# A change to a kernel

A Trainium2 kernel in Tile. Each change is traced through the code before it is run; then its result is given, and at the end why.

## The inputs

From the reference program:

~~~python
D_MODEL = 1024
BATCH = 1
SEQ = 256
DEPTH = 2
DEC_BATCH = 8
DEC_SEQ = 1
PAST_LEN = 2048
PAGE_SIZE = 128
N_EVEN = (DEPTH + 1) // 2
N_ODD = DEPTH // 2
D_FF = 2816
NORM_EPS = 1e-6
Q_BLOCK = 128
NEG_INF = -1e30
GDN_HEADS = 4
GDN_DK = 128
GDN_DV = 128
GDN_QK = GDN_HEADS * GDN_DK
GDN_VW = GDN_HEADS * GDN_DV
GDN_CONV_DIM = 2 * GDN_QK + GDN_VW
CONV_W = 4
GDN_CHUNK = 64
DIFF_HEADS = 4
DIFF_DQK = 64
DIFF_DV = 2 * DIFF_DQK
DIFF_QK = DIFF_HEADS * 2 * DIFF_DQK
DIFF_VW = DIFF_HEADS * DIFF_DV
DIFF_EPS = 1e-5
EVEN_IN = GDN_CONV_DIM + GDN_VW + 2 * GDN_HEADS + 2 * DIFF_QK + DIFF_VW
EVEN_OUT = GDN_VW + DIFF_VW
MLA_HEADS = 8
MLA_NOPE = 128
MLA_ROPE = 64
MLA_V = 128
Q_LORA = 384
KV_LORA = 256
ROPE_THETA = 10000.0
MLA_IN = Q_LORA + KV_LORA + MLA_ROPE
MLA_OUT = MLA_HEADS * MLA_V
MLA_SCALE = (MLA_NOPE + MLA_ROPE) ** -0.5
kernel_name = 'hybrid_gdn_diff_mla_macaron_step'
~~~

The reference program's inputs, by name, type and shape:

~~~text
x_prompt: float32 [1, 256, 1024]
x_sample: float32 [8, 1, 1024]
state_gdn_conv: float32 [1, 8, 3, 1536]
state_gdn_rec: float32 [1, 8, 4, 128, 128]
cache_diff_k: float32 [1, 160, 128, 8, 64]
cache_diff_v: float32 [1, 160, 128, 4, 128]
cache_mla_ckv: float32 [1, 160, 128, 256]
cache_mla_kpe: float32 [1, 160, 128, 64]
page_table: int32 [8, 16]
ffn_norm: float32 [2, 2, 1024]
mix_norm: float32 [2, 1024]
ffn_w_gate: float32 [2, 2, 1024, 2816]
ffn_w_up: float32 [2, 2, 1024, 2816]
ffn_w_down: float32 [2, 2, 2816, 1024]
even_w_in: float32 [1, 1024, 3592]
gdn_conv_w: float32 [1, 4, 1536]
gdn_a_log: float32 [1, 4]
gdn_dt_bias: float32 [1, 4]
gdn_norm: float32 [1, 128]
diff_lambda: float32 [1, 4, 64]
diff_subln: float32 [1, 128]
even_w_out: float32 [1, 1024, 1024]
mla_w_in: float32 [1, 1024, 704]
mla_q_norm: float32 [1, 384]
mla_w_uq: float32 [1, 384, 1536]
mla_kv_norm: float32 [1, 256]
mla_w_ukv: float32 [1, 256, 2048]
mla_w_out: float32 [1, 1024, 1024]
final_norm: float32 [1024]
~~~

## The kernel

This version passes the check below. Parts that the changes do not touch are left out, as marked.

~~~python
import math
from contextlib import ExitStack
import numpy as np
import concourse.bass as bass
import concourse.tile as tile
from concourse import mybir
from concourse._compat import with_exitstack
F32 = mybir.dt.float32
F32R = mybir.dt.float32r
BF16 = mybir.dt.bfloat16
I32 = mybir.dt.int32
AF = mybir.ActivationFunctionType
OP = mybir.AluOpType
AX = mybir.AxisListType
D = 1024
KD = 8
NP = 256
NS = 8
NT = NP + NS
FF = 2816
MF = FF // 128
NEG = -1e30
EPS = 1e-6
PAST = 2048
LAM_INIT = 0.8 - 0.6 * math.exp(-0.3 * 0)
MLA_SCALE = (128 + 64) ** -0.5
MAGIC = float(0x5F3759DF)
N_RAW = 2
BONUS = 150.0
# ... lines 30 to 36 stand in the diff
    p = np.arange(128)
    j64 = np.arange(64)
    cols, off = [], {}
    def add(name, a):
        a = np.asarray(a, np.float32).reshape(128, -1)
        off[name] = (sum(c.shape[1] for c in cols), a.shape[1])
        cols.append(a)
    same = (p[:, None] // 64) == (p[None, :] // 64)
    add("tri", same & (p[:, None] <= p[None, :]))
    add("bones", same)
    add("par", np.stack([p < 64, p >= 64], 1))
    q = p % 64
    r32 = np.arange(32)
    add("E", q[:, None] == j64[None, :])
    add("MI", q[:, None] <= j64[None, :])
    add("M1T", (q[:, None] // 2 == j64[None, :] // 2) & (q[:, None] % 2 == 0) & (j64[None, :] % 2 == 1))
    for s in (2, 4, 8, 16, 32):
        add(f"M{s}", (q[:, None] // (2 * s) == j64[None, :] // (2 * s)) & ((q[:, None] // s) % 2 == 1)
            & ((j64[None, :] // s) % 2 == 0))
    add("causal", np.concatenate([np.zeros((128, 128)), np.where(p[None, :] <= p[:, None], 0.0, NEG)], 1))
    add("mapsel", np.stack([(np.arange(8)[None, :] == 2 * h + (p[:, None] >= 64)) for h in range(4)], 1))
    add("maskH", np.where(p[None, :] % 8 == p[:, None] % 8, 0.0, NEG))
    add("selH", p[None, :] % 8 == p[:, None] % 8)
    add("selhM", (p[:, None] % 32 < 8) & ((p[:, None] % 32) // 2 == np.arange(4)[None, :]))
    add("odd", np.stack([p % 2 == 0, p % 2 == 1], 1))
    add("oh", np.broadcast_to(np.arange(63)[None, :] == 31, (128, 63)))
    add("h4", p[:, None] % 4 == np.arange(4)[None, :])
    b = np.arange(64)
    add("selfm", np.where((b[None, :] // 8 == b[None, :] % 8) & (p[:, None] < 8), 0.0, NEG))
    shm = np.arange(128)
    add("hmk", np.broadcast_to(shm % 8 == 2 * (shm // 8 % 4) + shm // 64, (128, 128)))
    add("ohb", p[:, None] == r32[None, :] % 8)
    add("rsel", np.stack([(r32 % 8 == 4 * t + p[:, None] // 32) & (r32 // 8 == p[:, None] % 4) for t in range(2)], 1))
    add("ilo", np.stack([p % 32 // 4 == 1, p % 32 // 4 != 1], 1))
    return np.concatenate(cols, 1), off
def _consts1():
    p = np.arange(128)
    cols, off = [], {}
    def add(name, a):
        a = np.asarray(a, np.float32).reshape(128, -1)
        off[name] = (sum(c.shape[1] for c in cols), a.shape[1])
        cols.append(a)
    inv = np.exp(np.float32(-math.log(10000.0)) * np.arange(0, 64, 2, dtype=np.float32) / np.float32(64)).astype(np.float32)
    pos = np.concatenate([np.arange(NP), np.full(NS, PAST)]).astype(np.float32)
    ang = (pos[None, :] * inv[p % 32][:, None]).astype(np.float32)
    sgn = np.where(p % 64 < 32, -1.0, 1.0)[:, None]
    add("cos", np.cos(ang.astype(np.float64)))
    add("sin", np.sin(ang.astype(np.float64)) * sgn)
    add("causal", np.concatenate([np.zeros((128, 128)), np.where(p[None, :] <= p[:, None], 0.0, NEG)], 1))
    add("maskH", np.where(p[None, :] % 8 == p[:, None] % 8, 0.0, NEG))
    add("selH", p[None, :] % 8 == p[:, None] % 8)
    add("selhM", (p[:, None] % 32) == np.arange(8)[None, :])
    b = np.arange(64)
    add("selfm", np.where((b[None, :] // 8 == b[None, :] % 8) & (p[:, None] < 8), 0.0, NEG))
    return np.concatenate(cols, 1), off
C0, OFF0 = _consts0()
C1, OFF1 = _consts1()
NCST = max(C0.shape[1], C1.shape[1])
VOFF = {}
_n = 0
for _name, _w in (("ffn", 32), ("mix", 16), ("fin", 8), ("cw", 48), ("dtb", 4), ("alog", 4), ("gn", 1),
                  ("sub", 1), ("qn", 3), ("kvn", 2), ("pi", 1)):
# ... lines 99 to 105 stand in the diff
B_UKV = N_BLOCKS - 352 - 176 - 64 - 32
RAW = range(B_UKV, B_UKV + 32)
class Op:
    def __init__(self, seq, thread, eng):
        self.seq, self.thread, self.eng = seq, thread, eng
        self.calls, self.acc = [], []
class Thread:
    def __init__(self, gen, prio, flow=False, bonus=0.0):
        self.gen, self.prio, self.flow, self.bonus = gen, prio, flow, bonus
        self.q = {}
        self.time, self.names, self.end, self.over = 0.0, (), 0.0, False
        self.marks = []
    def pending(self):
        return any(self.q.values())
class Virtual:
    def __init__(self, name, slots):
        self.name, self.slots, self.at, self.over = name, slots, None, False
class Slots:
    SHIFT = 20
    def __init__(self, clk, pool, name, n, shape):
        self.clk = clk
        self.real = [pool.tile(shape, F32, tag=f"{name}{i}", name=f"{name}{i}", bufs=1) for i in range(n)]
        self.owner = [None] * n
    def tile(self, keep=False):
        c, p = self.clk, self.real[0]
        v = Virtual(f"v{len(c.virtual)}", self)
        ap = bass.AP(p.tensor, len(c.virtual) << self.SHIFT, p.ap)
        c.virtual.append(v)
        if not keep and c.cur:
            c.segment.append(v)
        return ap
    def idle(self):
        w = self.clk.waiting
        return [i for i, o in enumerate(self.owner) if o is None or (o.over and not w.get(o.name))]
    def since(self, i, eng):
        o, c = self.owner[i], self.clk
        return c.last_use(c.reg.get(o.name, ()), eng) if o else 0.0
    def first(self, eng):
        return min((self.since(i, eng), i) for i in self.idle())
    def bind(self, v, eng):
        v.at = self.first(eng)[1]
        o = self.owner[v.at]
        self.clk.prev[v.name] = o.name if o else None
        self.owner[v.at] = v
class Clock:
    TOL = 60.0
    AHEAD = 12
    MARGIN = 60.0
    def __init__(self):
        self.free, self.reg, self.prev, self.rings = {}, {}, {}, {}
        self.pipe = self.hw = 0.0
        self.columns = {}
        self.spare = None
        self.seq = 0
        self.cur = self.atom = None
        self.waiting = {}
        self.done = {}
        self.virtual, self.segment = [None], []
    def virt(self, ap):
        return self.virtual[ap.offset >> Slots.SHIFT] if self.tracked(ap) else None
    def real(self, x):
        v = self.virt(x)
# ... lines 168 to 185 left out
            def tile(self, shape, dt, tag="", name="", bufs=bufs):
                t = pool.tile(shape, dt, tag=tag or name, name=name or tag, bufs=bufs)
                ring = clk.rings.setdefault((id(pool), tag or name), [])
                clk.prev[t.tensor.name] = ring[-bufs] if len(ring) >= bufs else None
                ring.append(t.tensor.name)
                return t
# ... lines 192 to 467 left out
def hybrid_trunk_kernel(ctx: ExitStack, tc: tile.TileContext, wall, xT, wba, vecs, cst0, cst1, ident_d, convst,
# ... lines 469 to 475 left out
    sb = clk.pool(ctx.enter_context(tc.tile_pool(name="sb", bufs=1)), 1)
    wp = clk.pool(ctx.enter_context(tc.tile_pool(name="wp", bufs=1)), 1)
    tmp = clk.pool(ctx.enter_context(tc.tile_pool(name="tmp", bufs=1)), 1)
    pp = clk.pool(ctx.enter_context(tc.tile_pool(name="pp", bufs=1, space=bass.MemoryType.PSUM)), 1)
    ctx.enter_context(tc.manual_schedule())
    banks = {t: Slots(clk, pp, "ps_" + t, n, [128, 512]) for t, n in (("pa", 2), ("pc", 1), ("pd", 3))}
    po, pe = (pp.tile([128, 512], F32, tag="ps_" + t, name="ps_" + t, bufs=1) for t in ("po", "pe"))
# ... lines 483 to 487 left out
    def small(name, w, bufs=3):
        return sb.tile([128, w], F32, tag="sm_" + name, name=name, bufs=bufs)
# ... lines 490 to 505 left out
                    self.raw[self.u] = wp.tile([128, 2048], F32, tag="raw", name="raw", bufs=N_RAW)
# ... lines 507 to 601 left out
    pt = sb.tile([128, 8 * NS], I32, name="pt")
# ... lines 603 to 611 left out
        return tuple(sb.tile([128, KD, NT], dt, tag=t, name="w" + t) for t in tags)
# ... lines 613 to 630 left out
    def sum_rows(out, tiles, i=0):
        for j, a in enumerate(tiles):
            mm(out, ones[:, 0:32], a, start=j == 0, stop=j == len(tiles) - 1, tile_position=(0, 32 * i))
    def norm_sums(n, c, scale, eps):
# ... lines 635 to 638 left out
        tr = t1(288, True)
        V.transpose(tr[0:m], nss[0:m])
        yield
        y = rsqrt(tr[0:m].rearrange("p (a b) -> p a b", b=32)[:, :, 0], 9, m)
        free(tr)
# ... lines 644 to 680 left out
    def run(*threads):
        loaders = [x.thread for x in ([LK] if LV is LK else [LK, LV])]
        clk.run([t if isinstance(t, tuple) else (t, False, 0.0) for t in threads], [W.thread] + loaders)
    def wait(*names):
        yield names
# ... lines 686 to 780 left out
    def finish_y():
        s = small("dss", 3, 1)
# ... lines 783 to 803 left out
    ptk = sb.tile([128, 2, 8 * NS], I32, name="ptk")
    class Loader:
        def __init__(self, name, width, index, slots):
            self.name, self.width, self.index = name, width, index
            self.tiles, self.slot, self.free = [], [], []
            self.retired, self.lent = set(), set()
            self.thread = Thread(None, 50)
            self.load(slots)
        def add(self, slots):
            service(self.thread, self.load, slots)
        def load(self, slots):
            self.free += slots
            while self.free and len(self.tiles) < len(self.index):
                slot = self.free.pop(0)
                if isinstance(slot, bass.AP):
                    t = slot
                else:
                    pool, tag, shape = slot
                    self.lent.add(tag)
                    t = pool.tile(shape, F32, tag=tag, name=self.name, bufs=1)
                    if len(shape) > 2:
                        t = t.rearrange("p a b -> p (a b)")
                    t = t[:, 0:self.width]
                src, ix = self.index[len(self.tiles)]
                G.indirect_dma_start(out=t, out_offset=None, in_=src, in_offset=bass.IndirectOffsetOnAxis(ap=ix, axis=0))
                self.tiles.append(t)
                self.slot.append(slot)
                done.add((self.name, len(self.tiles) - 1))
        def release(self, *ns):
            slots = [self.slot[n] for n in ns if not isinstance(self.slot[n], bass.AP)]
            self.lent -= {s[1] for s in slots}
            self.add([s for s in slots if s[1] not in self.retired])
            self.settle()
        def settle(self):
            if self.retired and not self.lent & self.retired:
                clk.done[self.name + " retired"] = 0.0
        def retire(self, tags):
            self.retired.update(tags)
            self.free = [s for s in self.free if isinstance(s, bass.AP) or s[1] not in self.retired]
            self.settle()
        def wait(self, *ns):
            yield tuple((self.name, n) for n in ns)
            yield clk.arrival([self.tiles[n] for n in ns])
    def scores(b, w, load, parts, SM, ready, cc, P, pT):
        n = w.shape[1] // len(parts)
        sp = ps("pc", True)
        for i, part in enumerate(parts):
            yield from load.wait(*part)
            for s in range(n):
                with clk.group():
                    for g in range(4):
                        mm(sp[32 * g:32 * g + 32, 0:128], w[:, n * i + s, :], load.tiles[part[g]][:, s * 128:s * 128 + 128],
                           start=i + s == 0, stop=n * i + s == w.shape[1] - 1, tile_position=(0, 32 * g))
            load.release(*part)
        yield from wait(ready)
        mm(sp[:, 128:136], ident, SM[:, b, :], start=True, stop=True)
        m = small("tm", 1)
        V.tensor_reduce(m, sp[:, 0:136], axis=AX.X, op=OP.max)
        yield
        t = sp[:, 256:384]
        T.transpose(t, m.to_broadcast([128, 128]), ident)
        mk = small("mk", 128, 1)
        V.tensor_tensor(mk, t, cc("maskH"), OP.add)
        M = small("tM", 1)
        V.tensor_reduce(M, mk, axis=AX.X, op=OP.max, negate=True)
        sm = small("tsm", 1)
# ... lines 870 to 876 stand in the diff
    def weigh(o, pT, load, strips, vs, dv):
        w = dv // 4
        for v, tiles in enumerate(strips):
            per = 4 // len(tiles)
            yield from load.wait(*tiles)
            with clk.group():
                if v == 3:
                    for j in range(4):
                        mm(o[32 * j:32 * j + 8, w * j:w * j + w], pT[0:8, 128:136], vs[0:8, w * j:w * j + w], start=False, stop=False,
                           tile_position=(0, 32 * j))
                for j in range(4):
                    mm(o[32 * j:32 * j + 8, 0:dv], pT[:, 32 * j + 8 * v:32 * j + 8 * v + 8],
                       load.tiles[tiles[j // per]][:, j % per * dv:(j % per + 1) * dv],
                       start=v == 0, stop=v == 3, tile_position=(0, 32 * j))
            load.release(*tiles)
    Q.dma_start(o_convold, convraw)
    state["xw"] = new_xw()
    stc = sb.tile([128, 12, 8], F32, name="stc")
    lamn = sb.tile([128, 1], F32, name="lamn")
    gexp = sb.tile([128, 4], F32, name="gexp")
    S.activation(lamn, ones[:, 0:1], AF.Tanh)
    rs = Rstd(1.0 / D, EPS)
    def boot():
        rs.sums = ps("pd", True)
        for k in range(KD):
            hilo(state["xw"][0][:, k, :], state["xw"][1][:, k, :], x[:, k, :], vc("ffn", k))
            q = t1()
            if k % 2:
                S.activation(q, x[:, k, :], AF.Square)
            else:
                G.tensor_tensor(q, x[:, k, :], x[:, k, :], OP.mult)
            mm(rs.sums[0:32, 0:NT], ones[:, 0:32], q, start=k == 0, stop=k == KD - 1)
            yield 0.0
        rs.set(None)
    def early():
        V.tensor_scalar(pt, pt, 32.0, vc("pi"), op0=OP.mult, op1=OP.add)
        for i in range(2):
            V.tensor_scalar(ptk[:, i, :], pt, 2.0, float(i), op0=OP.mult, op1=OP.add)
        yield
        t, cv = t1(96).rearrange("p (a b) -> p a b", a=12), cvs.rearrange("p (a i b) -> p a i b", a=12, i=3)
        cw = vc("cw", 0, 48).rearrange("p (a i) -> p a i", i=4)
        G.tensor_tensor(stc, cv[:, :, 0, :], cw[:, :, 0:1].to_broadcast([128, 12, 8]), OP.mult)
        for i in (1, 2):
            G.tensor_tensor(t, cv[:, :, i, :], cw[:, :, i:i + 1].to_broadcast([128, 12, 8]), OP.mult)
            G.tensor_tensor(stc, stc, t, OP.add)
        free(cvs)
        yield
        lv = lamv.rearrange("p (i d) -> p i d", i=4)
        t = t1(128).rearrange("p (i d) -> p i d", i=2)
        V.tensor_tensor(t, lv[:, 0::2, :], lv[:, 1::2, :], OP.mult)
        free(lamv)
        s = small("lams", 2)
        V.tensor_reduce(s, t, axis=AX.X, op=OP.add)
        e = small("lame", 2)
        S.activation(e, s, AF.Exp)
        V.scalar_tensor_tensor(lamn, e[:, 1:2], -LAM_INIT, e[:, 0:1], op0=OP.add, op1=OP.subtract)
        S.activation(gexp, vc("alog", 0, 4), AF.Exp)
        yield
    kvp = ExitStack()
    kv0 = clk.pool(kvp.enter_context(tc.tile_pool(name="kv0", bufs=1)), 1)
    index, KT, VT_ = [], {}, {}
    def keys(b):
        KT[b] = [range(len(index) + i, len(index) + i + 4) for i in (0, 4)]
        index.extend((kpool, ptk[:, i, 4 * b + g:4 * b + g + 1]) for i in range(2) for g in range(4))
# ... lines 941 to 951 stand in the diff
        return [t[:, i * 1056:i * 1056 + w] for i in range(t.shape[1] // 1056)]
    def extra(pool, tag, w, dk=KD):
        return halves(pool.tile([128, dk, NT], F32, tag=tag, name=tag), w)
    side = {}
    for i, a in enumerate(extra(sb, "ya", 1024) + extra(sb, "yb", 1024)):
        side[1 + i] = lambda a=a: LK.add([a])
    for i in range(N_KV):
        side[5 + i] = lambda i=i: LK.add([(kv0, f"kv{i}", [128, 1024])])
    run(boot(), urgent(rs.thread()), early(), flow(ffn(0, "mix", 0, rs, side=side)))
    def mixer0():
        with tc.tile_pool(name="m0", bufs=1) as mp_:
            mp = clk.pool(mp_, 1)
            xh, xl = state["xw"]
            rs = Rstd(1.0 / D, EPS, acc=state["acc"])
            def c0(name, i=0, n=None):
                o, w = OFF0[name]
                return cst[:, o + i:o + (i + n if n else w)]
            W.limit = (B_M0 + 224) // PIECE
            dqkv = mp.tile([128, 12, NT], F32, name="dqkv")
            DQ, DK, DV = dqkv[:, 0:4, :], dqkv[:, 4:8, :], dqkv[:, 8:12, :]
            VT = mp.tile([128, 2, 512], F32, name="VT")
            S2 = mp.tile([128, 12, NT], F32, name="S2")
            Q0, K0, V0 = S2[:, 0:4, :], S2[:, 4:8, :], S2[:, 8:12, :]
            MX = mp.tile([128, 512], F32, name="MX")
            CP = mp.tile([128, 12, 11], F32, name="CP")
            def proj():
                first = yield from lead(xh, xl, ("pa", "pa", "pd", "pc"))
                rb = yield from rs.get()
                for name in WIN:
                    if name == "z0":
                        yield from wait("vtok")
                    if first:
                        p = first.pop(0)
                    else:
                        p = ps("pa", True)
                        block(p[:, :NT], xh, xl, range(0, 4), True, False)
                        yield
                        block(p[:, :NT], xh, xl, range(4, 8), False, True)
                    g, h = name[:-1], int(name[-1])
                    if g == "dq":
                        V.scalar_tensor_tensor(DQ[:, h, :], p[:, :NT], 0.125, rb, op0=OP.mult, op1=OP.mult)
                    elif g == "dk":
                        V.tensor_tensor(DK[:, h, :], p[:, :NT], rb, OP.mult)
                    elif g == "dv":
                        V.tensor_tensor(DV[:, h, :], p[:, :NT], rb, OP.mult)
                    elif g == "z":
                        a, t = t1(), t1()
                        V.tensor_tensor(a, p[:, :NT], rb, OP.mult)
                        S.activation(t, a, AF.Tanh, scale=0.5)
                        V.scalar_tensor_tensor(DV[:, h, :], t, 1.0, a, op0=OP.add, op1=OP.mult)
                    else:
                        i = {"gq": 0, "gk": 4, "gv": 8}[g] + h
                        w = vc("cw", 4 * i, 4)
                        r = t1(NT + 3)
                        G.memset(r[:, 0:3], 0.0)
                        V.tensor_tensor(r[:, 3:NT + 3], p[:, :NT], rb, OP.mult)
                        y, t = t1(), t1()
                        S.activation(y, r[:, 3:NT + 3], AF.Copy, scale=w[:, 3:4])
                        S.activation(t[:, 0:NP], r[:, 0:NP], AF.Copy, scale=w[:, 0:1])
                        for j in (1, 2):
                            V.scalar_tensor_tensor(y[:, 0:NP], r[:, j:j + NP], w[:, j:j + 1], y[:, 0:NP],
                                                   op0=OP.mult, op1=OP.add)
# ... lines 1014 to 1064 left out
            egl = mp.tile([128, 2, 8], F32, name="egl")
            SS = mp.tile([128, 4, 128], F32, name="SS")
            def gdn():
                yield from wait("gk3", ("dsc", 0))
                for base, n0 in ((4, "gk"), (0, "gq")):
                    yield from wait(n0 + "3")
# ... lines 1071 to 1074 left out
                yield from wait("ba")
                ba = state["ba"]
                bp = ps("pd")
                for t in range(3):
                    m = 128 if t < 2 else NS
# ... lines 1080 to 1083 left out
                V.tensor_copy(bt[0:NS, 2, :], bp[0:NS, 16:24])
# ... lines 1085 to 1105 left out
                gp = small("gp", 16, 1)
# ... lines 1107 to 1109 left out
                gc = small("gc", 8, 1)
                V.tensor_copy(gc, cp[:, 0:8])
                gd = small("gd", 8, 1)
                V.tensor_tensor(gd, cp[:, 8:16], gc, OP.subtract)
                eg = small("eg", 8, 1)
                S.activation(eg, gc, AF.Exp)
                ekd = small("ekd", 8, 1)
# ... lines 1117 to 1120 left out
                kbc = small("kbc", 8, 1)
                V.tensor_tensor(kbc, bet8, eg, OP.mult)
                vbc = small("vbc", 8, 1)
# ... lines 1124 to 1161 left out
                yield from wait("gv3")
# ... lines 1163 to 1246 left out
            def gdn_s():
                yield from wait("gb", "gv3", "proj")
                wk, vT = (wp.tile([128, 2 * PIECE * 128], F32, tag=f"whl{i}", name=n, bufs=1) for i, n in enumerate(("gsw", "gsv")))
                recs = [a for t in ("xh", "xl") for h in extra(sb, t, 1056) for a in (h[:, 0:512], h[:, 512:1024])]
                for b in range(NS):
                    Q.dma_start(v3(recs[b], 4), rec[b])
                KK, QQ, KH, VV = (wk[:, 256 * i:256 * i + 256] for i in range(4))
                gr = mp.tile([128, 768], F32R, name="gsr")
# ... lines 1255 to 1260 left out
                gb = small("mfs", 64, 1)
# ... lines 1262 to 1267 left out
                egs = small("egs", 32, 1)
# ... lines 1269 to 1272 left out
                rs = small("grs", 4, 1)
                V.tensor_reduce(rs, t.rearrange("p (a c) -> p a c", a=4), axis=AX.X, op=OP.add)
                er = small("ger", 2, 1)
                S.activation(er, rs[:, 0:2], AF.Exp)
                he = small("ghe", 8, 1)
                V.tensor_tensor(he.rearrange("p (t h) -> p t h", t=2), c0("h4")[:, None, :].to_broadcast([128, 2, 4]),
                                er[:, :, None].to_broadcast([128, 2, 4]), OP.mult)
                hn = small("ghn", 8, 1)
# ... lines 1281 to 1286 left out
                kh = small("gkh", 32, 1)
# ... lines 1288 to 1290 left out
                                kh.rearrange("p (h b) -> p b h", h=4), OP.subtract)
                kq = t1(256)
                V.tensor_tensor(kq, KK, QQ, OP.mult)
                p = ps("pd")
                for t in range(2):
                    mm(p[:, t:t + 1], kq[:, 128 * t:128 * t + 128], ones[:, 0:1], start=True, stop=True)
                qk = small("gqk", 2, 1)
                V.tensor_copy(qk, p[:, 0:2])
                p = ps("pd")
                for t in range(2):
                    T.transpose(p[:, 128 * t:128 * t + 128], KH[:, 128 * t:128 * t + 128], ident)
                    T.transpose(p[:, 256 + 128 * t:384 + 128 * t], VV[:, 128 * t:128 * t + 128], ident)
                S.activation(kT, p[:, 0:256], AF.Copy)
                S.activation(vT, p[:, 256:512], AF.Copy)
                yield
                for t in range(2):
                    r4 = recs[4 * t:4 * t + 4]
                    def against(a):
                        p = ps("pd")
                        with clk.group():
                            for j in range(4):
                                c = 128 * t + 32 * j
                                mm(p[32 * j:32 * j + 32, :], a[:, c:c + 32], r4[j], start=True, stop=True, tile_position=(0, 32 * j))
                        return p
                    pk = against(KK)
                    tc_ = slice(128 * t, 128 * t + 128)
                    d, o = t1(128, True), t1(128, True)
                    for h in range(4):
                        V.scalar_tensor_tensor(d, pk[:, 128 * h:128 * h + 128], hn[:, 4 * t + h:4 * t + h + 1], d if h else vT[:, tc_],
                                               op0=OP.mult, op1=OP.add)
                    V.tensor_scalar(d, d, rs[:, 2 + t:3 + t], None, op0=OP.mult)
                    V.tensor_scalar(o, d, qk[:, t:t + 1], None, op0=OP.mult)
                    yield
                    pq = against(QQ)
                    for j in range(4):
                        e = egs.rearrange("p (h b) -> p h b", h=4)[:, :, 4 * t + j]
                        G.tensor_tensor(v3(r4[j], 4), v3(r4[j], 4), e[:, :, None].to_broadcast([128, 4, 128]), OP.mult)
                    for h in range(4):
                        V.scalar_tensor_tensor(o, pq[:, 128 * h:128 * h + 128], he[:, 4 * t + h:4 * t + h + 1], o, op0=OP.mult, op1=OP.add)
                    dh, dl = t1(128), t1(128)
                    S.activation(dh.bitcast(F32R), d, AF.Copy)
                    V.tensor_tensor(dl, d, dh, OP.subtract)
                    V.tensor_scalar(dl, dl, c0("ilo", 0, 1), None, op0=OP.mult)
                    V.scalar_tensor_tensor(dl, dh, c0("ilo", 1, 1), dl, op0=OP.mult, op1=OP.add)
                    V.tensor_tensor(v3(dx, 4), dl[:, None, :].to_broadcast([128, 4, 128]), c0("h4")[:, :, None].to_broadcast([128, 4, 128]), OP.mult)
                    free(d)
                    yield
                    for j in range(4):
                        rr = slice(32 * j, 32 * j + 12)
                        p = ps("pd")
                        mm(p, kT[rr, tc_], dx[rr, :], start=True, stop=True, tile_position=(32 * j, 0))
                        V.tensor_tensor(r4[j], r4[j], p, OP.add)
                        Q.dma_start(o_recs[4 * t + j], v3(r4[j], 4))
                    p = ps("pd")
                    T.transpose(p[:, 0:128], o, ident)
                    V.tensor_copy(Q0[:, :, NP + 4 * t:NP + 4 * t + 4], p[:, 0:128].rearrange("p (j i h) -> p i h j", j=4, h=4)[:, 0])
                    free(o)
                    yield
                done.add("gdns")
                LK.add(extra(sb, "xh", 1024) + extra(sb, "xl", 1024))
            VS = MX[0:8]
            SM = mp.tile([128, 8, 8], F32, name="SM")
# ... lines 1353 to 1359 stand in the diff
                    gr = slice(32 * g, 32 * g + 32)
                    q = QR[gr].rearrange("p s (h b) -> p s h b", h=4)[:, :, :, b:b + 1].to_broadcast([32, 4, 4, 8])
                    V.tensor_tensor(QW[b % 2][gr, :, :, g, :], q, c0("hmk")[gr].rearrange("p (s h m) -> p s h m", s=4, h=4), OP.mult)
            def dpv():
                yield from wait("dq3")
                V.tensor_copy(QSV, DQ[:, :, NP:NT])
                for s in range(4):
                    for g in range(4):
                        (V.tensor_copy if g % 2 else S.copy)(QR[32 * g:32 * g + 32, s, :],
                                                             DQ[32 * s:32 * s + 32, :, NP:NT])
                q_weights(0)
                done.add("qs")
                yield from wait("dk3")
                Q.dma_start(o_k, DK)
                pr = small("prs", 32, 1)
                V.tensor_tensor(pr.rearrange("p (h b) -> p h b", h=4), QSV, DK[:, :, NP:NT], OP.mult)
                yield
                p = ps("pd")
                for h in range(4):
                    mm(p[0:8, 0:8], c0("mapsel", 8 * h, 8), pr[:, 8 * h:8 * h + 8], start=h == 0, stop=h == 3)
                V.tensor_copy(SM, c0("selfm").rearrange("p (b c) -> p b c", b=8))
                V.tensor_tensor(SM[0:8], SM[0:8], p[0:8, None, 0:8].to_broadcast([8, 8, 8]), OP.add)
                done.add("self")
                yield from wait("dv3")
                Q.dma_start(o_v, DV)
                for b in range(2):
                    p = ps("pd")
                    for h in range(4):
                        T.transpose(p[:, h * 128:h * 128 + 128], DV[:, h, b * 128:b * 128 + 128], ident)
                    S.activation(VT[:, b, :], p, AF.Copy)
                    yield
                p = ps("pd")
                for h in range(4):
                    T.transpose(p[0:8, h * 128:h * 128 + 128], DV[:, h, NP:NT], ident)
                V.tensor_copy(VS, p[0:8, :])
                done.add("vtok")
                yield
            def diff_p():
                yield from wait("vtok")
                for h in range(4):
                    at = {}
                    for qb in range(2):
                        nk = 128 * (qb + 1)
                        pm = ps("pd"), ps("pd")
                        for m in range(2):
                            mr = slice(m * 64, m * 64 + 64)
                            mm(pm[m][:, 0:nk], DQ[mr, h, qb * 128:qb * 128 + 128], DK[mr, h, 0:nk], start=True, stop=True)
                        s = mp.tile([128, 512], F32, tag="dps", name="dps", bufs=1)
                        s3 = s[:, 0:2 * nk].rearrange("p (m k) -> p m k", m=2)
                        for m in range(2):
                            V.tensor_tensor(s3[:, m, :], pm[m][:, 0:nk], c0("causal")[:, 256 - nk:256], OP.add)
                        mx = small("dmx", 2)
                        V.tensor_reduce(mx, s3, axis=AX.X, op=OP.max, negate=True)
                        sm = small("dsm", 2)
                        for m in range(2):
                            S.activation(s3[:, m, :], s3[:, m, :], AF.Exp, bias=mx[:, m:m + 1], accum_out=sm[:, m:m + 1])
                        yield
                        V.reciprocal(sm, sm)
                        V.tensor_tensor(sm[:, 1:2], sm[:, 1:2], lamn, OP.mult)
                        V.tensor_scalar(s3[:, 1, :], s3[:, 1, :], sm[:, 1:2], None, op0=OP.mult)
                        V.scalar_tensor_tensor(s3[:, 0, :], s3[:, 0, :], sm[:, 0:1], s3[:, 1, :], op0=OP.mult, op1=OP.add)
                        yield
                        p = ps("pd")
                        for kb in range(qb + 1):
                            T.transpose(p[:, kb * 128:kb * 128 + 128], s[:, kb * 128:kb * 128 + 128], ident)
                        a = mp.tile([128, 256], F32, tag="dat", name="dat", bufs=2)
                        S.activation(a[:, 0:nk], p[:, 0:nk], AF.Copy)
                        at[qb] = a
                        yield
                    p = ps("pd")
                    for qb in range(2):
                        for kb in range(qb + 1):
                            mm(p[:, qb * 128:qb * 128 + 128], VT[:, kb, h * 128:h * 128 + 128], at[qb][:, kb * 128:kb * 128 + 128],
                               start=kb == 0, stop=kb == qb)
                    S.activation(DQ[:, h, 0:NP], p[:, 0:NP], AF.Copy)
                    yield
                done.add("diffp")
            def diff_s():
                G.memset(QW[0], 0.0)
                for a, _ in PE_:
                    G.memset(a[:, 136:160], 0.0)
                V.memset(po, 0.0)
                coef = small("coef", 1, 1)
                V.scalar_tensor_tensor(coef, c0("odd", 1, 1), lamn, c0("odd", 0, 1), op0=OP.mult, op1=OP.add)
# ... lines 1444 to 1452 stand in the diff
                    if b + 1 < NS:
                        q_weights(b + 1)
                    done.add(("dsc", b))
                    yield
            def diff_v():
# ... lines 1458 to 1464 stand in the diff
                    ob = mp.tile([128, 512], F32, tag="fob", name="ob", bufs=1)
                    V.tensor_tensor(ob.rearrange("p (h f) -> p h f", h=4), po.rearrange("p (h f) -> p h f", h=4),
                                    wsel[:, :, None].to_broadcast([128, 4, 128]), OP.mult)
                    done.add(("dpv", b))
                    yield
                    p = ps("pd")
                    for h in range(4):
                        mm(p[32 * h:32 * h + 32, 0:128], c0("oh", 31 - b, 32), ob[:, h * 128:h * 128 + 128], start=True, stop=True,
                           tile_position=(0, 32 * h))
                    if b == 0:
                        V.tensor_copy(AO, p[:, 0:128])
                    else:
                        V.tensor_tensor(AO, AO, p[:, 0:128], OP.add)
                    yield
                done.add("diffs")
                yield
            def out_half(mix, xw, acc):
                for m in range(KD):
                    o = ps("pa")
                    block(o[:, :NT], *mix, range(4), True, True)
                    if xw is None:
                        V.tensor_tensor(x[:, m, :], x[:, m, :], o[:, :NT], OP.add)
                    else:
                        x_update(m, o[:, :NT], 1.0, xw, "ffn", 8, acc)
                    yield 0.0
            def post_g():
                yield from wait("gdnp", "gdns", "proj", "kv retired")
                mh, ml = mix = mixed("ya")
                W.resume()
                def app(i, r):
                    V.scalar_tensor_tensor(Q0[:, i, :], Q0[:, i, :], vc("gn"), r[:, :NT], op0=OP.mult, op1=OP.mult)
                    V.scalar_tensor_tensor(Q0[:, i, :], Q0[:, i, :], 0.5, DV[:, i, :], op0=OP.mult, op1=OP.mult)
                    hilo(mh[:, i, :], ml[:, i, :], Q0[:, i, :])
                yield from head_norm([Q0[:, i, :] for i in range(4)], 1.0, 1.0 / 128, EPS, app)
                yield from out_half(mix, None, None)
                done.add("outg")
            def post_d():
                yield from wait("diffp", "gdnp")
                mh, ml = mix = mixed("yb")
                def app(i, r):
                    a = DQ[:, i, 0:NP]
                    V.scalar_tensor_tensor(a, a, vc("sub"), r[:, :NP], op0=OP.mult, op1=OP.mult)
                    V.tensor_scalar(a, a, 1.0 - LAM_INIT, None, op0=OP.mult)
                    hilo(mh[:, i, 0:NP], ml[:, i, 0:NP], a)
                yield from head_norm([DQ[:, i, :] for i in range(4)], 1.0, 1.0 / 128, 1e-5, app)
                yield from wait("diffs")
                ss = small("dss", 3, 1)
                sq = t1(128)
                S.activation(sq, AO, AF.Square, accum_out=ss[:, 0:1])
                V.tensor_scalar(ss[:, 1:2], ss[:, 0:1], 1.0 / 128, 1e-5, op0=OP.mult, op1=OP.add)
                r = rsqrt(ss[:, 1:2], 1)
                V.tensor_scalar(AO, AO, r, 1.0 - LAM_INIT, op0=OP.mult, op1=OP.mult)
                p = ps("pd")
                T.transpose(p[:, 0:128], AO, ident)
                q = p[:, 0:128].rearrange("p (h b) -> p h b", h=4)[:, :, 0:8]
                hilo(mh[:, :, NP:NT], ml[:, :, NP:NT], q, vc("sub"))
                yield from wait("outg")
                h2, l2 = new_xw()
                acc = sb.tile([128, NT], F32, tag="acc", name="acc", bufs=2)
                yield from out_half(mix, (h2, l2), acc)
                state["xw"], state["acc"] = (h2, l2), acc
            run(urgent(rs.thread()), urgent(post_d(), 40.0), diff_p(), diff_s(), diff_v(), urgent(gdn_s(), 80.0), urgent(gdn(), 80.0), dpv(), flow(proj(), 0.0), post_g())
# ... lines 1527 to 1529 left out
    LK = Loader("mk", 1280, [(kpepool, pt[:, 4 * b + g:4 * b + g + 1]) for b in range(NS) for g in range(4)],
                [])
    LV = Loader("mv", 1024, [(ckvpool, pt[:, 4 * (NS + b) + g:4 * (NS + b) + g + 1]) for b in range(NS) for g in range(4)],
                [])
    side = {1 + i: lambda i=i: LK.add([(kv1, f"mk{i}", [128, 1280])]) for i in range(N_MK)}
    side.update({N_MK + 1 + i: lambda i=i: LV.add([(kv1, f"mv{i}", [128, 1024])]) for i in range(N_MV)})
    for i, a in enumerate(extra(sb, "ya", 1024) + extra(sb, "yb", 1024)):
        side[16 + i] = lambda a=a: LV.add([a])
# ... lines 1538 to 1542 left out
    def mixer1():
        with tc.tile_pool(name="m1", bufs=1) as mp_:
            mp = clk.pool(mp_, 1)
# ... lines 1546 to 1552 left out
            CK = mp.tile([128, 2, NT], F32, name="CK")
            KZ = mp.tile([128, 2, NT], F32, name="KZ")
            G.memset(KZ, 0.0)
            CT = mp.tile([128, 3, 256], F32, name="CT")
            QLt = [mp.tile([128, KD, NT], F32, name="QA"), None]
            def qlat(h, c):
                return QLt[h // 4][:, 2 * (h % 4) + c, :]
            QP = mp.tile([128, 4, NT], F32, name="QP")
            CQ = mp.tile([128, KD, NT], F32R, tag="QB", name="CQ")
# ... lines 1562 to 1578 left out
            def bulk1():
# ... lines 1580 to 1616 left out
                LV.add(extra(sb, "xl", 1024))
# ... lines 1618 to 1648 left out
                LV.add([(wp, f"whl{i}", [128, 2 * PIECE * 128]) for i in range(N_SPL)])
                QLt[1] = mp.tile([128, KD, NT], F32, tag="QB", name="QB")
                for h in range(8):
# ... lines 1652 to 1657 left out
                    if h == 7:
                        LV.add(extra(sb, "xh", 1024))
                    yield
            def tok():
                yield from wait("ck")
                for b in range(3):
                    m = 128 if b < 2 else NS
# ... lines 1665 to 1670 left out
            def mla_p():
                yield from wait("ql1", "tok")
                for hg in range(2):
                    for qb in range(2):
# ... lines 1675 to 1677 left out
                        for g in range(4 // per):
# ... lines 1679 to 1686 left out
                            s = mp.tile([128, 512], F32, tag="mps", name="mps", bufs=2)
                            s3 = v3(s, per)
                            V.tensor_tensor(s3, v3(p, per), c1("causal")[:, 256 - nk:256][:, None, :].to_broadcast([128, per, nk]), OP.add)
                            mx, sm = small("mmx", 4), small("msm", 4)
# ... lines 1691 to 1697 left out
                            for kb in range(qb + 1):
                                if kb not in pt_:
                                    pt_[kb] = mp.tile([128, 512], F32, tag="mpt", name="mpt", bufs=3)
# ... lines 1701 to 1712 left out
                done.add("mp")
            QR = mp.tile([128, 10, 8, 8], F32, name="QR")
            QW = [mp.tile([128, 10, 4, 8], F32, name=f"QW{i}") for i in range(2)]
            PE_ = [(mp.tile([128, 160], F32, name=f"P{i}"), mp.tile([128, 160], F32, name=f"PT{i}")) for i in range(2)]
            SM = mp.tile([128, 8, 8], F32, name="SM")
# ... lines 1718 to 1725 left out
            def q_rope():
                yield from wait("qp")
                quarters(lambda s, gr: (QR[gr, 8 + s % 2, s // 2::2, :], QP[32 * s:32 * s + 32, :, NP:NT]))
            def mla_s():
                for a in QW:
                    G.memset(a, 0.0)
                for a, _ in PE_:
                    G.memset(a[:, 136:160], 0.0)
                V.memset(po, 0.0)
                for i in range(2):
                    yield from wait(f"ql{i}")
                    quarters(lambda s, gr: (QR[gr, s:8:4, 4 * i:4 * i + 4, :],
                                            QLt[i][32 * s:32 * s + 32, :, NP:NT].rearrange("p (h c) b -> p c h b", c=2)))
                yield from wait("qp")
                q_weights(0)
                for b in range(NS):
                    P, pT = PE_[b % 2]
                    if b > 1:
                        yield from wait(("mpv", b - 2))
                    r_ = yield from scores(b, QW[b % 2].rearrange("p s g h -> p s (g h)"), LK,
                                           [range(4 * b, 4 * b + 4)], SM, "mself", c1, P, pT)
                    state["inv", b] = r_
                    if b + 1 < NS:
# ... lines 1749 to 1751 left out
            def mla_self():
                yield from wait("ql0", "ql1", "qp", "ck")
                fp = ps("pd")
                fq = fp[0:32, 0:64].rearrange("p (b h) -> p b h", b=8)
                for j in range(2):
                    pr = small("mpr", 64, 2).rearrange("p (b h) -> p b h", b=8)
# ... lines 1758 to 1761 left out
                pr = small("mpr", 64, 2).rearrange("p (b h) -> p b h", b=8)
# ... lines 1763 to 1766 left out
                fs = small("mfs", 64, 1).rearrange("p (b h) -> p b h", b=8)
                V.tensor_tensor(fs[0:32], fq, c1("selhM")[0:32, None, :].to_broadcast([32, 8, 8]), OP.mult)
                sf = small("msf", 8, 1)
# ... lines 1770 to 1774 left out
            def mla_v():
                for b in range(NS):
                    yield from wait(("msc", b), "tok")
                    r_ = state["inv", b]
                    yield from weigh(po, PE_[b % 2][1], LV, [[4 * b + v] for v in range(4)], CT[:, 2, :], 256)
                    wsel = small("twsel", 8)
                    V.tensor_scalar(wsel, c1("selhM"), r_, None, op0=OP.mult)
                    oc = t1(keep=True)
                    S.activation(oc[:, 0:256], po[:, 0:256], AF.Copy)
# ... lines 1784 to 1794 left out
            def tail():
                yield from wait("mp", "ms")
# ... lines 1797 to 1821 left out
def _pack(inp):
# ... lines 1823 to 1833 left out
    base = {"gq": 0, "gk": 512, "gv": 1024, "z": 1536, "dq": 2056, "dk": 2568, "dv": 3080}
    sel = np.concatenate([w[:, base[n[:-1]] + 128 * int(n[-1]):][:, :128] for n in WIN], 1)
# ... lines 1836 to 1862 left out
def _layout(inp):
# ... lines 1864 to 1870 left out
    tab = inp["page_table"].reshape(NS, 4, 4)
    ptab = np.concatenate([np.repeat(a.reshape(4 * NS, 4).T, 32, axis=0) for a in (tab, tab.transpose(0, 2, 1))], 1)
# ... lines 1873 to 1927 left out
~~~

## The check

Each version is built for the chip and then run in the instruction-level simulator with its race detector on. The run must end, and the outputs must be finite and agree with the reference within bounds. A version can fail by a data race, a semaphore race, a deadlock, NaN or inf, wrong values, a read of memory that it has not written, or a refusal by the build. The simulator fills memory that was never written with NaN and refuses most reads of bytes that still belong to an earlier tile. Tile gives a tile its slot at its first write; tiles of one tag take their slots in the order in which the code first writes them, while other ready work may be reordered; a deadlock over slots is found when the kernel is built.

## Change 1, to the kernel above

~~~diff
--- before.py
+++ after.py
@@ -30,7 +30,8 @@
 PIECE = 4
 N_SPL = 6
 LOOK = 5
-N_KV = 15
+N_KV = 14
+LEAD = 4
 N_MK, N_MV = 10, 2
 SCRATCH = 4096
 def _consts0():
@@ -99,7 +100,7 @@
     VOFF[_name] = (_n, _w)
     _n += _w
 NV = _n
-WIN = [n + str(h) for n in ("dq", "dk", "dv", "gk", "gq", "gv", "z") for h in range(4)]
+WIN = [n + str(h) for n in ("dq", "dk", "gk", "gq", "dv", "gv", "z") for h in range(4)]
 N_BLOCKS = 352 + 176 + 224 + 64 + 2 * (352 + 176) + 56 + 48 + 16 + 16 + 64 + 352 + 176
 B_M0 = 352 + 176
 N_UNITS = (N_BLOCKS + 15) // 16
@@ -870,7 +871,7 @@
         S.activation(P[:, 0:136], sp[:, 0:136], AF.Exp, bias=M, accum_out=sm)
         V.transpose(pT, P)
         mm(sp[:, 384:385], cc("selH"), sm, start=True, stop=True)
-        r = small("tr", 1)
+        r = small("tr", 1, LEAD + 2)
         V.reciprocal(r, sp[:, 384:385])
         free(sp)
         return r
@@ -941,11 +942,12 @@
     def values(b):
         VT_[b] = [range(len(index) + i, len(index) + i + 2) for i in (0, 2, 4, 6)]
         index.extend((vpool, ptk[:, i, 4 * (NS + b) + g:4 * (NS + b) + g + 1]) for g in range(4) for i in range(2))
-    keys(0)
+    for b in range(LEAD):
+        keys(b)
     for b in range(NS):
-        if b + 1 < NS:
-            keys(b + 1)
         values(b)
+        if b + LEAD < NS:
+            keys(b + LEAD)
     LK = LV = Loader("kv", 1024, index, [])
     def halves(t, w):
         t = t.rearrange("p a b -> p (a b)")
@@ -1353,7 +1355,7 @@
             QSV = mp.tile([128, 4, 8], F32, name="QSV")
             QR = mp.tile([128, 4, 32], F32, name="QR")
             QW = [mp.tile([128, 4, 4, 4, 8], F32, name="QW")] * 2
-            PE_ = [(mp.tile([128, 160], F32, name=f"P{i}"), mp.tile([128, 160], F32, name=f"PT{i}")) for i in range(2)]
+            PE_ = [(mp.tile([128, 160], F32, name=f"P{i}"), mp.tile([128, 160], F32, name=f"PT{i}")) for i in range(LEAD)]
             AO = mp.tile([128, 128], F32, name="AO")
             def q_weights(b):
                 for g in range(4):
@@ -1444,9 +1446,9 @@
                 state["coef"] = coef
                 yield from wait("qs")
                 for b in range(NS):
-                    P, pT = PE_[b % 2]
-                    if b > 1:
-                        yield from wait(("dpv", b - 2))
+                    P, pT = PE_[b % LEAD]
+                    if b >= LEAD:
+                        yield from wait(("dpv", b - LEAD))
                     r_ = yield from scores(b, QW[b % 2].rearrange("p s h g m -> p (s h) (g m)"), LK,
                                            KT[b], SM, "self", c0, P, pT)
                     state["inv", b] = r_
@@ -1458,7 +1460,7 @@
                 for b in range(NS):
                     yield from wait(("dsc", b), "vtok")
                     r_ = state["inv", b]
-                    yield from weigh(po, PE_[b % 2][1], LV, VT_[b], VS, 512)
+                    yield from weigh(po, PE_[b % LEAD][1], LV, VT_[b], VS, 512)
                     V.tensor_tensor(r_, r_, state["coef"], OP.mult)
                     wsel = small("wsel", 4)
                     V.tensor_scalar(wsel, c0("selhM"), r_, None, op0=OP.mult)
~~~

### Trace

1. Hunks in order.
   - Constants: `N_KV` 15 to 14, new `LEAD = 4`. Tags kv0..kv13, each [128, 1024] F32.
   - `WIN`: "dv" moves behind "gk" and "gq". This sets the order in which `proj` fills `DQ`, `DK`, `K0`, `Q0`, `DV`, `V0`.
   - `scores`: tag sm_tr goes from 3 buffers to 6, in both mixers.
   - Index order: keys 0..3 first, then values(b) followed by keys(b+4).
   - `PE_` in mixer0: four pairs P0..P3 and PT0..PT3 of [128, 160] instead of two.
   - `diff_s`: `PE_[b % LEAD]`, with a wait on ("dpv", b-4) from b = 4.
   - `diff_v`: `PE_[b % LEAD][1]`.

2. Space. Each kv tile is 1024*4 = 4096 bytes per partition, so the kv0 pool loses 4096. Four new [128, 160] tiles cost 4*640 = 2560 in m0. Three more sm_tr slots cost 3*32 = 96 if padded to 32 bytes. While kv0 and m0 both live the sum falls by 1440 bytes. In mixer1 only the 96 bytes remain as growth. Its total cannot be formed from the printed lines, so that is a small open risk.

3. Names. `LEAD` is at module level, and no printed line rebinds it; the helper `lead(...)` in `proj` differs in case. `side[5 + i]` now has keys 5..18 beside 1..4 for the halves of ya and yb, so none collide. Each 2112-word ya or yb tile gives two halves, so the loader starts with 14 + 4 = 18 slots.

4. Does the host pack weights in the new order? `_pack` builds `sel` by `for n in WIN`, and `proj` iterates `for name in WIN`. Both follow the same list. There are still 28 entries, so `N_BLOCKS` and `W.limit` hold. The banks from `lead` still carry the first four names, dq0..dq3.

5. Index positions. `keys(b)` computes its ranges from `len(index)` before extending. K0 is 0..7, K1 8..15, K2 16..23, K3 24..31, V0 32..39, K4 40..47, V1 48..55, K5 56..63. The last trips are V3, K7, then V4 to V7, 128 entries in all. `keys` runs for 0..3 and for b+4 with b = 0..3, so KT has all eight. `values(b)` keeps g outer and i inner, matching its four two-tile strips.

6. Can the shared FIFO loader deadlock, since `LK = LV` and a load happens only when a slot comes free? At first 18 slots hold K0, K1 and two tiles of K2. `scores` for b = 0 waits for four tiles, multiplies, and calls `load.release(*part)`, which loads again only into freed kv slots, not into the ya and yb halves. Trips 0 to 3 need no `dpv`, so they drain 32 key tiles even if `vtok` is late. The kv slots then hold V0 and six tiles of K4.
   - At b = 4 `diff_s` waits for ("dpv", 0). `diff_v` needs ("dsc", 0), already done, and V0, already resident; it frees eight slots.
   - At b = 7 K7 lies behind V3, and the wait is on ("dpv", 3), which needs V3. V3 lies before K7 in the list.
   - Every V_b follows K_b, so the earliest unconsumed entry always has a consumer that can proceed.
   
   The queue order itself therefore gives no cycle.

7. Does the later dv order close a cycle through `vtok`? `dpv` takes dq3, then dk3 and sets "self", then dv3, then "vtok". `proj` waits on "vtok" only at "z0", and dv and gv are both before z. So `proj` reaches dv3 without `vtok`. `scores` needs "qs" and "self", both from dq and dk only. `gdn` starts on "gk3" and ("dsc", 0), neither depending on dv. Its later wait on "gv3" precedes z in `proj`. `gdn_s` waits for "proj", which ends after z, which needs `vtok`, which needs only dv3 and pd banks.

8. Could held banks block it? `scores` keeps the one pc bank across `wait(ready)`, while "self" is produced with pd banks, and `proj` past the `lead` blocks uses pa. What `gdn` holds across its "gv3" wait is left out. The producer of gv3 needs no pd bank in the printed lines.

9. `DV` reuse. `DV[:, h, :]` is written by dv, read by `dpv` for `o_v` and the transposes, then overwritten in the z branch. The line `if name == "z0": yield from wait("vtok")` still puts the z writes after those reads are emitted, and Tile orders the accesses.

10. `VS = MX[0:8]` is written by `dpv` before "vtok", which `diff_v` awaits. Now `gdn` can begin before that write. Does `gdn` put something in `MX`? Those lines are left out. Before the change `gdn` and `dpv` were already separate threads with no printed order between them after gk3 and dsc 0, and `VS` stays live through all of `diff_v`, beside `gdn`. The printed lines show no clash.

11. `PE_` reuse. b = 0..3 use pairs 0..3; b = 4 reuses pair 0 only after ("dpv", 0), which `diff_v` sets after `weigh` has emitted its reads of PT0. b = 7 reuses pair 3 after ("dpv", 3). Producer and consumer both use `b % LEAD`, so indices agree.
   Unwritten bytes: `V.transpose(pT, P)` reads all 160 columns. The loop `for a, _ in PE_: G.memset(a[:, 136:160], 0.0)` covers all four P tiles, and the activation writes 0:136. pT is written whole before `weigh` reads it.

12. sm_tr. r_0..r_3 may be live together, held in `state["inv", b]`, and read by `V.tensor_tensor(r_, r_, state["coef"], OP.mult)` and the `wsel` line. With 6 slots, the seventh tile (b = 6) is made after ("dpv", 2), so r_0 is finished with. The old 3 slots would not have sufficed for a lead of four; the diff raises them. In mixer1 the lead stays two under `if b > 1`, and six slots are ample. tm, tM and tsm live only within one `scores` call.

13. `QW` is one tile listed twice. `q_weights(b + 1)` runs after `scores(b)` returns, so its writes follow the emitted matmul reads in program order, and Tile supplies the semaphores. The extra lead does not alter this. po keeps its sole writer loop in `diff_v`, with `start=v == 0`.

14. Retirement. "kv retired" needs the lent tags among the retired to be released. The call to `retire` is left out. `diff_v` releases every strip and depends on none of `post_g`, so the printed waits leave no cycle.

15. Weighing. The riskiest new access is the rewriting of P0/PT0 and r slots with a lead of four; `yield from wait(("dpv", b - LEAD))` and `small("tr", 1, LEAD + 2)` close it. The moved dv is covered by the wait at "z0". What remains is hidden: `MX` in `gdn`, 96 bytes in mixer1, bank holds under the earlier `gdn` start. The forecast is that it passes.

Verdict before the run: it passes the check (chance of passing: 77 in 100).

### Result

The version passed the check. It also gave the right result on a Trainium2 chip.

## Why change 1 passed

A near version deadlocked:

~~~text
DeadlockException: Deadlock detected!
Tile raw_3627 (needed by I-3678, InstDMACopy from kernel.py::379) is waiting for a slot of tag 'raw' (without tag= or offset=, a tile's tag is its name) of pool 'wp' (bufs=2); all of that tag's slots are held by raw_3015, raw_3205.
Tile tr_3589 (needed by I-3640, InstReciprocal from kernel.py::379) is waiting for a slot of tag 'sm_tr' of pool 'sb' (bufs=3); all of that tag's slots are held by tr_3028, tr_3190, tr_3372.
If the tiles on a line above must be live at the same time, raise bufs= for their tag or give some of them another tag.
  line 1913, in kernel: with tile.TileContext(nc) as tc:
~~~

From that version to this one:

~~~diff
--- before.py
+++ after.py
@@ -872,5 +872,5 @@
         V.transpose(pT, P)
         mm(sp[:, 384:385], cc("selH"), sm, start=True, stop=True)
-        r = small("tr", 1)
+        r = small("tr", 1, LEAD + 2)
         V.reciprocal(r, sp[:, 384:385])
         free(sp)
~~~

The easiest place to break was the number of `r` tiles alive at once. `scores` allocates one per batch, and it stays live until `diff_v` reads it in `V.tensor_tensor(r_, r_, state["coef"], OP.mult)` and the `wsel` line. With `LEAD = 4`, `scores` for b = 0 to 3 may be emitted before any of these reads, so four can be live. From b = 4, `yield from wait(("dpv", b - LEAD))` ensures that the reads of r_(b-4) are already emitted. `small("tr", 1, LEAD + 2)` gives six slots.

The near version kept three. Its message says that tr_3589, needed by an InstReciprocal, waits for `sm_tr` (bufs=3), held by three earlier tiles. That fits `V.reciprocal(r, sp[:, 384:385])` of the fourth batch. The reads that free the first slot likely stood later in the emitted order, behind the blocked reciprocal. The `raw` line is likely a consequence, since the one-line diff does not touch that tag.

The rule, from the message and Tile's stated behaviour: tiles of one tag live together must not outnumber its slots. The kernel before change 1 was safe with three, since its wait on ("dpv", b - 2) left at most two live.

The trace in hindsight. The cause was reached: step 12 decided it, counting r_0..r_3 live together and stating "The old 3 slots would not have sufficed for a lead of four", which the near run bears out. Step 13 has a false sentence. Step 13 says "po keeps its sole writer loop in `diff_v`"; `mla_v` also loops `weigh(po, ...)`, and `diff_s` and `mla_s` memset `po`. Three counts of steps 2, 5 and 6 are right: 1440 bytes saved, 128 entries, 18 first slots. Steps 7 (who sets "proj"), 8, 10 and 14 rested partly on left-out lines. The result settles the doubts about mixer1's space and a build deadlock, and for that run the values. The safety of `MX` on every schedule is shown by neither the printed lines nor one run.

To carry over. When a producer is let run further ahead of its consumer, count for every tag it allocates, small per-batch results included, how many tiles are live before the consumer's last read is emitted, and compare that with the tag's bufs.
